# A change to a kernel

A Trainium2 kernel in Tile. Each change is traced through the code before it is run; then its result is given, and at the end why.

## The inputs

From the reference program:

~~~python
D_MODEL = 1024
BATCH = 1
SEQ = 512
DEPTH = 1
CHUNK = 64
Q_BLOCK = 128
EPS = 1e-6
D_FF = 2816
N_MOD = 9
GDN_HEADS = 4
GDN_DK = 128
GDN_DV = 128
CONV_K = 4
MLA_HEADS = 4
MLA_NOPE = 128
MLA_ROPE = 64
MLA_V = 128
MLA_Q_LORA = 384
MLA_KV_LORA = 256
ROPE_BASE = 10000.0
GDN_WIDTH = GDN_HEADS * GDN_DV
MLA_WIDTH = MLA_HEADS * MLA_V
MIX_WIDTH = GDN_WIDTH + MLA_WIDTH
IN_SPLITS = (GDN_HEADS * GDN_DK,
             GDN_HEADS * GDN_DK,
             GDN_WIDTH,
             GDN_WIDTH,
             GDN_HEADS,
             GDN_HEADS,
             MLA_Q_LORA,
             MLA_KV_LORA,
             MLA_ROPE)
N_IN = sum(IN_SPLITS)
IN_OFFSETS = tuple(int(o) for o in np.cumsum(IN_SPLITS)[:-1])
kernel_name = "hybrid_gdn_mla_macaron_adaln_block"
~~~

The reference program's inputs, by name, type and shape:

~~~text
x: float32 [1, 512, 1024]
c: float32 [1, 1024]
positions: int32 [1, 512]
w_ada: float32 [1, 1024, 9216]
b_ada: float32 [1, 9216]
ffn1_w_in: float32 [1, 1024, 5632]
ffn1_w_out: float32 [1, 2816, 1024]
w_in: float32 [1, 1024, 2760]
gdn_conv_w: float32 [1, 4, 1536]
gdn_a_log: float32 [1, 4]
gdn_dt_bias: float32 [1, 4]
gdn_norm_w: float32 [1, 128]
mla_q_norm_w: float32 [1, 384]
mla_w_uq: float32 [1, 384, 768]
mla_kv_norm_w: float32 [1, 256]
mla_w_ukv: float32 [1, 256, 1024]
qkn_q_nope: float32 [1, 128]
qkn_q_rope: float32 [1, 64]
qkn_k_nope: float32 [1, 128]
qkn_k_rope: float32 [1, 64]
mla_out_norm_w: float32 [1, 128]
w_out: float32 [1, 1024, 1024]
ffn2_w_in: float32 [1, 1024, 5632]
ffn2_w_out: float32 [1, 2816, 1024]
~~~

## The kernel

This version passes the check below. Parts that the changes do not touch are left out, as marked.

~~~python
import math
from contextlib import contextmanager
import numpy as np
import concourse.bass as bass
import concourse.tile as tile
from concourse import mybir
from concourse.masks import make_identity
from concourse._compat import with_exitstack
F32 = mybir.dt.float32
F32R = mybir.dt.float32r
I32 = mybir.dt.int32
AF = mybir.ActivationFunctionType
ALU = mybir.AluOpType
AX = mybir.AxisListType
P = 128
NT = 512
D = 1024
KT = D // P
NB = NT // P
DFF = 2816
FT = DFF // P
EPS = 1e-6
HALF = NT // 2
KPARTS = ((0, 8), (8, 8), (16, 6))
PLAIN = 4
STEPS = {0: "up0", 1: "up1", 3: "s2", 4: "s3", 6: "s1", 9: "s4", 12: "gate1"}
def drain(*gens):
    gens = list(gens)
    while gens:
        for g in list(gens):
            if next(g, "end") == "end":
                gens.remove(g)
class Side:
    def __init__(self, wide=1):
        self.todo, self.open, self.wide, self.at = [], [], wide, 0
    def add(self, *gens):
        self.todo.extend(gens)
    def step(self, n=1):
        for _ in range(n):
            while len(self.open) < self.wide and self.todo:
                self.open.append(self.todo.pop(0))
            if not self.open:
                return
            self.at %= len(self.open)
            if next(self.open[self.at], "end") == "end":
                self.open.pop(self.at)
            else:
                self.at += 1
    def flush(self):
        while self.open or self.todo:
            self.step()
class Rates:
    def __init__(self, sides, rates):
        self.sides, self.rates, self.at = sides, rates, 0
    def step(self, n=1):
        self.at += n
        for side, r in zip(self.sides, self.rates):
            side.step(int(self.at * r + .01) - int((self.at - n) * r + .01))
class Block:
    def __init__(self, ctx, tc, ins, out):
        self.ctx, self.tc, self.nc, self.ins, self.out = ctx, tc, tc.nc, ins, out
        self.cp = ctx.enter_context(tc.tile_pool(name="cp", bufs=1))
        self.sp = ctx.enter_context(tc.tile_pool(name="sp", bufs=4))
        self.wp = ctx.enter_context(tc.tile_pool(name="wp", bufs=4))
        self.slots = ctx.enter_context(tc.tile_pool(name="slots", bufs=56))
        self.late = None
        self.psa = ctx.enter_context(tc.tile_pool(name="psa", bufs=3, space=bass.MemoryType.PSUM))
        self.psb = ctx.enter_context(tc.tile_pool(name="psb", bufs=5, space=bass.MemoryType.PSUM))
# ... lines 69 to 72 left out
    def name(self, s):
        self.n += 1
        return f"{s}{self.n}"
    def slot(self, dt=F32, s="s", late=False):
        pool = self.slots if not (late and self.late) else self.late
        return pool.tile([P, NT], dt, tag="slot", name=self.name(s))
    def const(self, shape, dt=F32, s="c"):
        n = self.name(s)
        return self.cp.tile(shape, dt, tag=n, name=n)
    def small(self, w, s="m", bufs=4):
        return self.sp.tile([P, w], F32, tag=f"{s}{w}", name=self.name(s), bufs=bufs)
    def acc(self):
        return self.psa.tile([P, NT], F32, tag="a", name=self.name("pa"))
    def aux(self):
        return self.psb.tile([P, NT], F32, tag="b", name=self.name("pb"))
    def load(self, dst, src):
        return self.nc.sync.dma_start(dst, src)
    @contextmanager
    def traced(self):
        every = self.nc.cur_bb.bb.instructions
        last, found = every[-1], []
        yield found
        found += every[next(k for k in reversed(range(len(every))) if every[k] is last) + 1:]
    def follow(self, ins, name):
        self.tc.add_manual_dep(ins, name, mybir.DependencyInfo(
            mybir.DependencyClass.NoSync, mybir.DependencyReason.DATA), reason="issue order")
    @contextmanager
    def in_order(self):
        with self.traced() as block:
            yield
        self.ends = {}
        for i in block:
            if i.engine in self.ends:
                self.follow(i, self.ends[i.engine])
            self.ends[i.engine] = i.name
    @contextmanager
    def matmuls_in_order(self, after=None):
        self.loose = set()
        with self.traced() as block:
            yield
        for i in block:
            if i.engine == mybir.EngineType.PE and i.name not in self.loose:
                if after:
                    self.follow(i, after)
                after = i.name
        self.last_mm = after
    @contextmanager
    def behind(self):
        ends = self.ends
        with self.traced() as block:
            yield
        for i in block:
            if i.engine in ends:
                self.follow(i, ends[i.engine])
    def table(self, *args, **kw):
        ins = self.nc.scalar.activation(*args, **kw).ins
        if self.tabled:
            self.follow(ins, self.tabled)
        self.tabled = ins.name
# ... lines 132 to 147 left out
    def split_w(self, raw, hi, lo):
        self.nc.scalar.copy(hi, raw)
        self.nc.vector.tensor_tensor(out=lo, in0=raw, in1=hi.bitcast(F32), op=ALU.subtract)
    def w_tiles(self):
        t = lambda dt, tag: self.wp.tile([P, 8, P], dt, tag=tag, name=self.name(tag))
        return t(F32, "wr"), t(F32R, "wh"), t(F32R, "wl")
    def unit(self, src, kts=8):
        raw, hi, lo = self.w_tiles()
        self.load(raw[:, :kts, :], src.rearrange("(k p) f -> p k f", p=P))
        self.split_w(raw[:, :kts, :], hi[:, :kts, :], lo[:, :kts, :])
        return hi, lo
    def unit_wide(self, src):
        raw, hi, lo = self.w_tiles()
        self.load(raw.rearrange("p (k e) f -> p k (e f)", k=4), src.rearrange("(k p) f -> p k f", p=P))
        self.split_w(raw, hi, lo)
        half = lambda w, e: w.rearrange("p (k e) f -> p k e f", k=4)[:, :, e, :]
        return [(half(hi, e), half(lo, e)) for e in range(2)]
    def unit_krab(self):
        w = self.ins["w_in"][0]
        raw, hi, lo = self.w_tiles()
        self.nc.gpsimd.memset(raw[:, :, 72:], 0.0)
        self.load(raw[:, :, 0:64], w[:, 2696:2760].rearrange("(k p) f -> p k f", p=P))
        self.load(raw[:, :, 64:72], w[:, 2048:2056].rearrange("(k p) f -> p k f", p=P))
        self.split_w(raw, hi, lo)
        return hi, lo
# ... lines 173 to 175 left out
        def up(w1, f0, f1):
            for f in range(f0, f1):
                cols(w1, f * P)
                cols(w1, DFF + f * P)
# ... lines 180 to 195 left out
    def prefetch(self, n):
        while len(self.ready) < n and self.specs:
            self.ready.append(self.specs.pop(0)())
    def next_unit(self, ahead=1):
        self.prefetch(1 + ahead)
        return self.ready.pop(0)
    def mm3(self, out, wh, wl, xh, xl, start, stop):
        mm = self.nc.tensor.matmul
        mm(out, wh, xh, start=start, stop=False)
        mm(out, wh, xl, start=False, stop=False)
        mm(out, wl, xh, start=False, stop=stop)
    def dense(self, p, unit, xs, ts=slice(0, NT), k0=0, k1=KT, last=KT - 1, off=0):
        hi, lo = unit
        for k in range(k0, k1):
            xh, xl = xs[k + off]
            self.mm3(p[:, ts], hi[:, k, :], lo[:, k, :], xh[:, ts], xl[:, ts], k + off == 0, k + off == last)
# ... lines 212 to 242 left out
        def raw(b, j):
            pt = self.aux()
            for t in range(4):
                nc.tensor.transpose(pt[:, t * P:(t + 1) * P], self.xtok[b][j][:, t * P:(t + 1) * P], self.ident)
            nc.vector.tensor_copy(xall[:, 4 * j:4 * j + 4, b * P:(b + 1) * P], pt.rearrange("p (t c) -> p t c", t=4))
        tiles = [(b, j) for b in range(NB) for j in range(2)]
# ... lines 249 to 259 left out
        def columns(kt, sg, pg):
            k = slice(kt, kt + 1)
            for m in range(2):
                nc.tensor.matmul(pg[:, 256 + m:257 + m], sg[:, m * P:m * P + P], self.sel4, start=True, stop=True)
            nc.vector.tensor_tensor(out=self.c1[:, k], in0=pg[:, 256:257], in1=self.vT[:, k], op=ALU.add)
            nc.vector.scalar_tensor_tensor(out=self.c2[:, k], in0=pg[:, 257:258], scalar=1.0, in1=self.vT[:, 8 + kt:9 + kt],
                                           op0=ALU.add, op1=ALU.add)
        def weights(kt):
            raw, hi, lo = loads[kt][1]
            self.split_w(raw[:, :6, :], hi[:, :6, :], lo[:, :6, :])
            return hi, lo
# ... lines 271 to 317 left out
    def phase0_load(self, kt):
        a1, win = self.ins["w_ada"][0], self.ins["ffn1_w_in"][0]
        a = self.p0.tile([P, KT, 2, P], F32, tag="ar", name=self.name("ar"))
        w = self.w_tiles()
        def ada():
            for m in range(2):
                self.load(a[:, :, m, :], a1[:, m * D + kt * P:m * D + (kt + 1) * P].rearrange("(k p) n -> p k n", p=P))
        ada()
        self.loaded = self.load(w[0][:, :6, :].rearrange("p (m j) f -> p m (j f)", m=2),
                  win[kt * P:(kt + 1) * P, :].rearrange("p (m f) -> p m f", m=2)[:, :, :384])
        return a, w
    def phase0_cols(self, kt, a):
        nc = self.nc
        pg = self.aux()
        for q in range(4):
            for e in range(2):
                kc = 2 * q + e
                nc.tensor.matmul(pg[32 * q:32 * q + 32, :256], self.sc[:, kc:kc + 1].to_broadcast([P, 32]),
                                 a[:, kc], start=(e == 0), stop=(e == 1), tile_position=(0, 32 * q))
        sg = self.slot(s="sg")[:, :256]
        nc.scalar.copy(sg, pg[:, :256])
        return sg, pg
    def new_h(self):
        self.h = [(self.slot(F32R, "hh"), self.slot(F32R, "hl")) for _ in range(KT)]
    def rstd_diag(self, v):
        return self.diag(self.rms_cols(v, v.shape[1], D))
    def diag(self, r):
        nc = self.nc
        n = r.shape[1]
        dg = self.slot(s="dg")
        for i in range(n):
            nc.vector.tensor_scalar(out=dg[:, i * P:(i + 1) * P], in0=self.ident, scalar1=r[:, i:i + 1], scalar2=None,
                                    op0=ALU.mult)
        return dg
    def spread_diag(self, dg, n):
        nc = self.nc
        pr = self.aux()
        nc.tensor.matmul(pr[:, :n * P], self.ones, dg[:, :n * P], start=True, stop=True)
        rb = self.slot(s="rb")
        nc.scalar.copy(rb[:, :n * P], pr[:, :n * P])
        return rb
# ... lines 359 to 361 left out
        def low(kt, t):
            hh, hl = self.h[kt]
            nc.vector.scalar_tensor_tensor(out=hl[:, ts], in0=t, scalar=shift[:, kt:kt + 1],
                                           in1=hh[:, ts].bitcast(F32), op0=ALU.add, op1=ALU.subtract)
# ... lines 366 to 375 left out
    def square_in(self, t, ts, acc):
        nc = self.nc
        w = ts.stop - ts.start
        if t == 0:
            nc.scalar.activation(acc[:, ts], self.xT[t][:, ts], AF.Square)
            return
        sq = self.slot(s="sq")
        nc.scalar.activation(sq[:, :w], self.xT[t][:, ts], AF.Square)
        eng = nc.gpsimd if w < NT and ts.start == 0 else nc.vector
        eng.tensor_tensor(out=acc[:, ts], in0=acc[:, ts], in1=sq[:, :w], op=ALU.add)
    def norm_half(self, half, acc, j, keep=False):
        ts = slice(half * HALF, half * HALF + HALF)
        dg = self.rstd_diag(self.colsum(acc[:, ts]))
        yield
        rb = self.spread_diag(dg, HALF // P)
        for k in range(0, KT, 2):
            self.modulate(range(k, k + 2), ts, rb, self.mod[j + 1], self.mod[j], self.tm if keep else None)
            yield
# ... lines 394 to 408 left out
    def colsum(self, sq):
        nc = self.nc
        n = sq.shape[1] // P
        pc = self.aux()
        for b in range(n):
            nc.tensor.matmul(pc[:, b:b + 1], sq[:, b * P:(b + 1) * P], self.ones[:, 0:1], start=True, stop=True)
        return pc[:, :n]
    def rms_cols(self, v, n, width):
        nc = self.nc
        ve = self.small(n, "ve")
        nc.vector.tensor_scalar(out=ve, in0=v, scalar1=1.0 / width, scalar2=EPS, op0=ALU.mult, op1=ALU.add)
        return self.rsqrt(ve, n)
    def ada_rest(self, groups, late=False):
# ... lines 422 to 424 left out
        def pair(kc, o):
            src = a1[kc * P:(kc + 2) * P, o:o + NT]
            if late:
                a = [self.slot(s="ar") for _ in range(2)]
                for e in range(2):
                    self.load(a[e], src[e * P:(e + 1) * P])
                return a
            a = self.early.tile([P, 2, NT], F32, tag="ar", name=self.name("ar"), bufs=3)
            self.load(a, src.rearrange("(k p) n -> p k n", p=P))
            return [a[:, e] for e in range(2)]
        for g in groups:
            accs = []
            for c in range(4 * g, min(4 * g + 4, 14)):
                acc = self.slot(s="aa") if late else self.early.tile([P, NT], F32, tag="aa", name=self.name("aa"), bufs=6)
                for kc in range(0, KT, 2):
# ... lines 440 to 445 left out
                    yield
                    if waiting and kc in (2, 4):
                        if next(waiting, "end") == "end":
                            waiting = None
# ... lines 450 to 456 left out
    def ada_columns(self, g, accs):
# ... lines 458 to 469 left out
        col = self.const([P, 4 * n], s="mod")
        src = pt.rearrange("p (s q) -> p s q", s=4)[:, :, 0:32 * n:32]
        bias = self.vT[:, 16 + 16 * g:16 + 16 * g + 4 * n].rearrange("p (q s) -> p s q", s=4)
        nc.vector.tensor_tensor(out=col.rearrange("p (q s) -> p s q", s=4), in0=src, in1=bias, op=ALU.add)
        for h in range(n // 2):
            j = 2 + 2 * g + h
            part = col[:, 8 * h:8 * h + 8]
            if j in (4, 7):
                nc.vector.tensor_scalar(out=part, in0=part, scalar1=1.0, scalar2=None, op0=ALU.add)
            if j in (2, 8):
                nc.vector.tensor_scalar(out=part, in0=part, scalar1=0.5, scalar2=None, op0=ALU.mult)
            self.mod[j] = part
    def glu(self, pg, pu, late=False):
        nc = self.nc
        s = self.slot(s="sg")
        nc.scalar.activation(s, pg, AF.Silu)
        a = self.slot(s="af")
        nc.vector.tensor_tensor(out=a, in0=s, in1=pu, op=ALU.mult)
        ah, al = self.slot(F32R, "ah", late), self.slot(F32R, "al", late)
        nc.scalar.copy(ah, a)
        nc.vector.tensor_tensor(out=al, in0=a, in1=ah.bitcast(F32), op=ALU.subtract)
        return ah, al
    def proj(self, p=None):
        u = self.next_unit()
        p = p or self.acc()
        self.dense(p, u, self.h)
        return p
    def late_enter(self, n):
        self.late_pool = self.tc.tile_pool(name="late", bufs=n)
        self.late = self.late_pool.__enter__()
    def late_exit(self):
        self.late_pool.__exit__(None, None, None)
        self.late = None
    def ffn1(self):
        with self.tc.tile_pool(name="p0", bufs=3) as self.p0:
            with self.in_order():
                pu = self.phase0()
        self.late_pool = self.tc.tile_pool(name="early", bufs=4)
        self.early = self.late_pool.__enter__()
        with self.behind():
            act = [self.glu(pu[f], pu[3 + f]) for f in range(3)]
        side, consts = Side(), Side()
        side.add(self.ada_rest((0, 1)))
        consts.add(self.mixer_consts())
        def units(f0, f1):
            for f in range(f0, f1):
                ps = []
                for _ in range(2):
                    u, p = self.next_unit(), self.acc()
                    for k in (0, 4):
                        self.dense(p, u, self.h, k0=k, k1=k + 4)
                    side.step()
                    ps.append(p)
                side.step(1)
                consts.step()
                act.append(self.glu(*ps, f >= 17))
        with self.behind():
            units(3, 6)
# ... lines 528 to 533 left out
    def down(self, act, gate, norm):
        nc = self.nc
        accum = self.slot(s="na")
        full, ha, hb = slice(0, NT), slice(0, HALF), slice(HALF, NT)
        def finish(t, ts, p):
            nc.vector.scalar_tensor_tensor(out=self.xT[t][:, ts], in0=p[:, ts], scalar=gate[:, t:t + 1],
                                           in1=self.xT[t][:, ts], op0=ALU.mult, op1=ALU.add)
            self.square_in(t, ts, accum)
        def parts(t, ts, units=None, fine=False):
            p = self.acc()
            for i, (k0, n) in enumerate(KPARTS):
                u = units[i] if units else self.next_unit()
                if fine:
                    self.dense(p, u, act, ts, 0, 4, FT - 1, k0)
                    yield
                self.dense(p, u, act, ts, 4 if fine else 0, n, FT - 1, k0)
                yield
            finish(t, ts, p)
# ... lines 552 to 554 left out
        for t in range(last):
            if t == 1:
                self.masks()
            for i, _ in enumerate(parts(t, full)):
                side.step((2, 1, 2)[i])
        side.flush()
        drain(parts(last, ha))
        units = [self.next_unit(ahead=0) for _ in KPARTS]
        with self.matmuls_in_order():
            drain(parts(last + 1, ha, units))
            self.new_h()
            na = self.norm_half(0, accum, norm)
            for i, _ in enumerate(parts(last + 1, hb, units, True)):
                if i in (1, 3, 4):
                    next(na, None)
                if i % 2:
                    self.prefetch(i // 2 + 1)
            for i, _ in enumerate(parts(last, hb)):
                drain(na)
                self.prefetch(3)
        return self.norm_half(1, accum, norm)
    def store(self, t, blocks):
        nc = self.nc
        b0, n = blocks[0], len(blocks)
        p = self.aux()
        for i, b in enumerate(blocks):
            nc.tensor.transpose(p[:, i * P:(i + 1) * P], self.xT[t][:, b * P:(b + 1) * P], self.ident)
        o = self.slot(s="o")
        nc.scalar.copy(o[:, :n * P], p[:, :n * P])
        self.load(self.out[0][b0 * P:(b0 + n) * P, t * P:(t + 1) * P].rearrange("(b p) n -> p b n", p=P),
                  o[:, :n * P].rearrange("p (b n) -> p b n", b=n))
    def ffn2(self, nb):
        with self.tc.tile_pool(name="ws", bufs=1) as self.ws:
            ps = self.first_units(3, nb, 2, (7, 18, 15))
            with self.in_order():
                self.ffn2_rest(ps)
    def token_sums(self, k, which):
        nc, v = self.nc, self.nc.vector
        a, b = self.tm[k], self.tm[k + 4]
        lo, hi = slice(0, HALF), slice(HALF, NT)
        shift = self.mod[6][:, k + 4:k + 5]
        stt = v.scalar_tensor_tensor
        if which == 0:
            self.tv[k] = t = self.slot(s="tv")
            v.tensor_tensor(out=t[:, lo], in0=a[:, lo], in1=a[:, hi], op=ALU.subtract)
            stt(out=t[:, hi], in0=b[:, hi], scalar=shift, in1=t[:, lo], op0=ALU.add, op1=ALU.add)
            names = ("t1", "t2")
        else:
            old, t = self.tv[k], self.slot(s="tv")
            stt(out=t[:, lo], in0=b[:, hi], scalar=self.dsh[:, k:k + 1], in1=a[:, hi], op0=ALU.add, op1=ALU.subtract)
            stt(out=t[:, hi], in0=b[:, lo], scalar=shift, in1=old[:, hi], op0=ALU.add, op1=ALU.subtract, reverse1=True)
            names = ("t3", "t4")
        fh, fl = self.slot(F32R, "fh"), self.slot(F32R, "fl")
        for name, part in zip(names, (lo, hi)):
            self.T[name].append((fh[:, part], fl[:, part]))
        nc.scalar.copy(fh, t)
        yield
        v.tensor_tensor(out=fl, in0=t, in1=fh.bitcast(F32), op=ALU.subtract)
    def pair_tasks(self, f, base, add):
        nc, v, w = self.nc, self.nc.vector, self.ins["ffn2_w_in"][0]
        r = {}
        flat = lambda t: t.rearrange("p k f -> p (k f)")
        A, B = slice(0, NT), slice(NT, 2 * NT)
        def tiles(names, tags, dt, bufs):
            for n, tag in zip(names, tags):
                r[n] = self.ws.tile([P, 2 * NT], dt, tag=tag, name=self.name(tag), bufs=bufs)
        def load():
            for n, c in (("g", f * P), ("u", DFF + f * P)):
                t = self.wp.tile([P, 8, P], F32, tag="wr", name=self.name("wr"))
                self.load(t, w[:, c:c + P].rearrange("(k p) f -> p k f", p=P))
                r[n] = flat(t)
        def sums():
            tiles(("x", "y"), ("sx", "sy"), F32, 1)
            v.tensor_tensor(out=r["y"][:, A], in0=r["g"][:, A], in1=r["g"][:, B], op=ALU.add)
            v.tensor_tensor(out=r["x"][:, A], in0=r["u"][:, A], in1=r["g"][:, A], op=ALU.add)
        def sums2():
            v.scalar_tensor_tensor(out=r["x"][:, B], in0=r["y"][:, A], scalar=-1.0, in1=r["u"][:, A], op0=ALU.mult,
                                   op1=ALU.subtract)
            v.tensor_tensor(out=r["y"][:, B], in0=r["u"][:, B], in1=r["x"][:, B], op=ALU.subtract)
        def hi(name, src, part=slice(0, 2 * NT)):
            def go():
                if name == "g1":
                    r["g1h"], r["g1l"] = self.slot(F32R, "gh"), self.slot(F32R, "gl")
                elif name == "y":
                    tiles(("yh", "yl"), ("yh", "yl"), F32R, 2)
                else:
                    for e in "hl":
                        r[name + e] = flat(self.wp.tile([P, 8, P], F32R, tag="w" + e, name=self.name("w" + e)))
                nc.scalar.copy(r[name + "h"], r[src][:, part])
            return go
        def lo(name, src, part=slice(0, 2 * NT)):
            def go():
                v.tensor_tensor(out=r[name + "l"], in0=r[src][:, part], in1=r[name + "h"].bitcast(F32), op=ALU.subtract)
            return go
        def early_copy(name, part):
            def go():
                if name not in r:
                    r[name] = self.slot(s=name)
                nc.scalar.copy(r[name][:, part], r["A"][:, :HALF])
            return go
        L, H = slice(0, HALF), slice(HALF, NT)
        def both():
            v.tensor_tensor(out=r["cc"], in0=r["cc"], in1=r["BC"], op=ALU.add)
        def gate0():
            v.tensor_tensor(out=r["uc"][:, H], in0=r["uc"][:, L], in1=r["BC"][:, H], op=ALU.add)
            nc.scalar.activation(r["uc"][:, H], r["uc"][:, H], AF.Silu, scale=-1.0)
        def gate1():
            nc.scalar.activation(r["cc"][:, H], r["cc"][:, H], AF.Silu, scale=-1.0)
        def act1():
            v.tensor_tensor(out=r["cc"][:, H], in0=r["cc"][:, H], in1=r["A"][:, :HALF], op=ALU.mult)
        def act0():
            v.tensor_tensor(out=r["cc"][:, L], in0=r["cc"][:, L], in1=r["uc"][:, H], op=ALU.mult)
            r["ah"] = self.slot(F32R, "ah")
            nc.scalar.copy(r["ah"], r["cc"])
        def act_low():
            al = self.slot(F32R, "al")
            v.tensor_tensor(out=al, in0=r["cc"], in1=r["ah"].bitcast(F32), op=ALU.subtract)
            self.act.append((r["ah"], al))
        r["do"] = dict(load=load, sums=sums, sums2=sums2)
        for n, src, part in (("u", "u", slice(0, 2 * NT)), ("x", "x", slice(0, 2 * NT)), ("y", "y", slice(0, 2 * NT)), ("g1", "g", B)):
            r["do"][n] = hi(n, src, part), lo(n, src, part)
        for at, go in ((-11, load), (-7, sums), (-5, sums2), (-6, hi("u", "u")), (-4, lo("u", "u")), (-4, hi("x", "x")),
                       (-3, lo("x", "x")), (-3, hi("y", "y")), (-2, lo("y", "y")), (-1, hi("g1", "g", B)),
                       (0, lo("g1", "g", B)), (1, early_copy("cc", L)), (4, early_copy("uc", L)), (7, early_copy("cc", H)),
                       (8, both), (9, gate1), (11, act1), (13, gate0), (15, act0), (16, act_low)):
            if base > 0 or at > 0:
                add(base + at, go)
        return r
    def product(self, r, what):
        if "A" not in r:
            r["A"], r["BC"] = self.aux(), self.aux()
        L, H = slice(0, HALF), slice(HALF, NT)
        b = lambda k0, ts: [(self.h[k][0][:, ts], self.h[k][1][:, ts]) for k in range(k0, k0 + 4)]
        out, w, part, xs, start, stop = {
            "up0": (r["A"][:, L], "u", 0, b(0, L), True, False), "up1": (r["BC"][:, L], "u", 1, b(4, L), True, True),
            "s2": (r["A"][:, L], "x", 1, self.T["t2"], False, False), "s3": (r["BC"][:, H], "x", 0, self.T["t3"], True, False),
            "s1": (r["A"][:, L], "y", 0, self.T["t1"], False, False), "s4": (r["A"][:, L], "y", 1, b(4, H), False, True),
            "gate1": (r["BC"][:, H], "g1", 0, self.T["t4"], False, True)}[what]
        mm, kw = self.nc.tensor.matmul, dict(skip_group_check=True)
        for k, (xh, xl) in enumerate(xs):
            c = slice(part * NT + k * P, part * NT + k * P + P)
            wh, wl = r[w + "h"][:, c], r[w + "l"][:, c]
            mm(out, wh, xh, start=start and k == 0, stop=False, **kw)
            mm(out, wh, xl, start=False, stop=False, **kw)
            mm(out, wl, xh, start=False, stop=stop and k == 3, **kw)
    def ffn2_rest(self, ps):
        nc = self.nc
        self.act, self.tv = [], [None] * 4
        self.T = {n: [] for n in ("t1", "t2", "t3", "t4")}
        sh = self.mod[6]
        self.dsh = self.const([P, 4], s="dsh")
        nc.vector.tensor_tensor(out=self.dsh, in0=sh[:, 4:8], in1=sh[:, 0:4], op=ALU.subtract)
        w2 = self.ins["ffn2_w_out"][0]
        gate = self.mod[8]
        full = slice(0, NT)
        tasks, fill = {}, {}
        add = lambda at, go: tasks.setdefault(at, []).append(go)
        n = FT - PLAIN
        stop = 7 * (n - 1)
        pairs = [self.pair_tasks(PLAIN + j, 7 * j, add) for j in range(n)]
        def tick(to):
            for at in sorted(t for t in tasks if t <= to):
                for go in tasks.pop(at):
                    go()
        def finish(t, ts, p):
            nc.vector.scalar_tensor_tensor(out=self.xT[t][:, ts], in0=p[:, ts], scalar=gate[:, t:t + 1],
                                           in1=self.xT[t][:, ts], op0=ALU.mult, op1=ALU.add)
        def down(k0, m, start, rate):
            r, first = {}, None
            def load(i):
                raw, hi, lo = self.w_tiles()
                self.load(raw.rearrange("p (k e) f -> p k (e f)", k=4),
                          w2[k0 * P:(k0 + m) * P, 2 * i * P:(2 * i + 2) * P].rearrange("(k p) f -> p k f", p=P))
                r[i] = raw, hi, lo
            def low(i):
                raw, hi, lo = r[i]
                nc.vector.tensor_tensor(out=lo, in0=raw, in1=hi.bitcast(F32), op=ALU.subtract)
            def k_step(t, k):
                if k == 0:
                    r["p"] = self.acc()
                half = lambda w: w.rearrange("p (k e) f -> p k e f", k=4)[:, k, t % 2, :]
                _, hi, lo = r[t // 2]
                xh, xl = self.act[k0 + k]
                self.mm3(r["p"], half(hi), half(lo), xh, xl, k == 0, k == m - 1)
                if k == m - 1:
                    p = r["p"]
                    add(at(t * m + k) + 1, lambda: finish(t, full, p))
            at = lambda i: start + int(i / rate)
            for i in range(KT // 2):
                s = at(2 * m * i)
                do = [lambda i=i: load(i), lambda i=i: nc.scalar.copy(r[i][1], r[i][0]), lambda i=i: low(i)]
                if s < 4:
                    first = do
                    continue
                for a, go in zip((8, 4, 3), do):
                    add(s - a, go)
            for t in range(KT):
                for k in range(m):
                    fill.setdefault(at(t * m + k), []).append(lambda t=t, k=k: k_step(t, k))
            return first
        d0 = down(0, 4, 1, 1.3)
        for c in (1, 2):
            down(4 * c, 4, 28 * c + 10, 32 / 28)
        down(12, 4, 94, 1.28)
        w1 = self.ins["ffn2_w_in"][0]
        def raw(i):
            t = self.wp.tile([P, 8, P], F32, tag="wr", name=self.name("wr"))
            c = (i % 2) * DFF + (i // 2) * P
            self.load(t, w1[:, c:c + P].rearrange("(k p) f -> p k f", p=P))
            return t
        raws, split, accs = {}, {3: self.next_unit(ahead=0)}, {0: ps[0], 1: ps[1], 2: ps[2]}
        def unit_split(i):
            hi, lo = (self.wp.tile([P, 8, P], F32R, tag=t, name=self.name(t)) for t in ("wh", "wl"))
            nc.scalar.copy(hi, raws[i])
            split[i] = hi, lo
            yield
            nc.vector.tensor_tensor(out=lo, in0=raws[i], in1=hi.bitcast(F32), op=ALU.subtract)
        def glu(f):
            s = self.slot(s="sg")
            nc.scalar.activation(s, accs[2 * f], AF.Silu)
            a = self.slot(s="af")
            nc.vector.tensor_tensor(out=a, in0=s, in1=accs[2 * f + 1], op=ALU.mult)
            ah, al = self.slot(F32R, "ah"), self.slot(F32R, "al")
            nc.scalar.copy(ah, a)
            self.act.append((ah, al))
            yield
            nc.vector.tensor_tensor(out=al, in0=a, in1=ah.bitcast(F32), op=ALU.subtract)
        def products(i):
            accs[i] = self.aux() if i == 3 else self.acc()
            self.dense(accs[i], split[i], self.h)
        def of(go):
            if isinstance(go, tuple):
                go[0]()
                yield
                go[1]()
            else:
                go()
        do, do1 = pairs[0]["do"], pairs[1]["do"]
        T = lambda i: self.token_sums(i % 4, i // 4)
        for i in (4, 5, 6, 7):
            raws[i] = raw(i)
        steps = [T(0), T(1), T(2), unit_split(4), glu(0), (products, 3), T(3), unit_split(5), (do["load"],), (products, 4), T(4),
                 glu(1), unit_split(6), T(5), (products, 5), of(do["sums"]), of(do["sums2"]), unit_split(7), (d0[0],), T(6),
                 of(do["u"]), glu(2), (products, 6), of(do["x"]), (do1["load"],), T(7), of(do["y"]), of(tuple(d0[1:])),
                 (products, 7), glu(3), of(do["g1"])]
        waiting = None
        for g in steps:
            if isinstance(g, tuple):
                g[0](*g[1:])
                continue
            next(g, None)
            if waiting:
                next(waiting, None)
            waiting = g
        next(waiting, None)
        k0, m = 16, 6
        units, ends = {}, {}
        def unit_load(t):
            raw = self.wp.tile([P, 8, P], F32, tag="wr", name=self.name("wr"))[:, :m, :]
            self.load(raw, w2[k0 * P:(k0 + m) * P, t * P:(t + 1) * P].rearrange("(k p) f -> p k f", p=P))
            units[t] = [raw]
        def unit_hi(t):
            units[t] += [self.wp.tile([P, 8, P], F32R, tag=w, name=self.name(w))[:, :m, :] for w in ("wh", "wl")]
            nc.scalar.copy(units[t][1], units[t][0])
        def unit_lo(t):
            raw, hi, lo = units[t]
            nc.vector.tensor_tensor(out=lo, in0=raw, in1=hi.bitcast(F32), op=ALU.subtract)
        def steps_of(t, a, b, ts=full):
            if a == 0 and t not in ends:
                ends[t] = self.aux() if t == 3 else self.acc()
            self.dense(ends[t], units[t][1:], self.act[k0:], ts, a, b, m - 1)
        for t, s in enumerate((stop - 5, stop - 3, stop - 1, stop + 1)):
            add(s, lambda t=t: unit_load(t))
        for t, s in enumerate((stop, stop + 2, stop + 4, stop + 6)):
            add(s, lambda t=t: unit_hi(t))
            add(s + 1, lambda t=t: unit_lo(t))
        last = {stop + 2: (0, 0, 2), stop + 4: (0, 2, 4), stop + 5: (1, 0, 2), stop + 7: (1, 2, 4), stop + 8: (2, 0, 2),
                stop + 10: (2, 2, 4), stop + 11: (0, 4, 5)}
        for s in range(0, stop + 13):
            tick(s)
            for j in range(n):
                if s - 7 * j in STEPS:
                    self.product(pairs[j], STEPS[s - 7 * j])
            for go in fill.pop(s, []):
                go()
            if s in last:
                steps_of(*last[s])
        assert not fill
        for t in range(4, KT):
            unit_load(t)
# ... lines 845 to 869 left out
        for half in range(2):
# ... lines 871 to 873 left out
            if half == 0:
                self.store(t - 1, range(NB))
            else:
                self.store(t, range(2))
        self.store(t, range(2, 4))
    def bc(self, col, n, w=P):
        return col.unsqueeze(2).to_broadcast([col.shape[0], n, w])
    def mixer_consts(self):
# ... lines 882 to 885 left out
        with self.tc.issue_after(self.loaded.ins):
            self.load(cw[:48, :], ins["gdn_conv_w"][0].rearrange("j (t p) -> (j t) p", p=P))
            self.load(pos_i, ins["positions"].rearrange("o (b p) -> (o b) p", p=P))
            row = 48
            self.vcol = {}
            for name, n in (("mla_q_norm_w", 3), ("mla_kv_norm_w", 2), ("gdn_norm_w", 1), ("qkn_q_nope", 1),
                            ("qkn_k_nope", 1), ("mla_out_norm_w", 1)):
                self.load(cw[row:row + n, :], ins[name].rearrange("o (t p) -> (o t) p", p=P))
                self.vcol[name] = row
                row += n
            o = 0
            for name, n in (("gdn_a_log", 4), ("gdn_dt_bias", 4), ("qkn_q_rope", 64), ("qkn_k_rope", 64)):
                self.load(vb[:, o:o + n], ins[name][0].partition_broadcast(P))
                o += n
        self.alog, self.dtb, self.gqr, self.gkr = vb[:, 0:4], vb[:, 4:8], vb[:, 8:72], vb[:, 72:136]
# ... lines 901 to 913 left out
        for i in range(32):
            nc.gpsimd.memset(fr[:, i:i + 1], float(np.float32(10000.0 ** (-i / 32.0))))
        ang = self.slot(s="ang")[:, :P]
        av = ang.rearrange("p (b i) -> p b i", b=NB)
# ... lines 918 to 924 left out
        for nm, gain, sc in (("q", self.gqr, 192.0 ** -0.5), ("k", self.gkr, 1.0)):
            both = self.slot(s="rope").rearrange("p (e b c) -> p e b c", e=2, b=NB)
            c, s = both[:, 0], both[:, 1]
            for j in range(2):
                gj = gain[:, 32 * j:32 * j + 32].unsqueeze(1).to_broadcast([P, NB, 32])
                go = gain[:, 32 - 32 * j:64 - 32 * j].unsqueeze(1).to_broadcast([P, NB, 32])
                nc.vector.scalar_tensor_tensor(out=c[:, :, 32 * j:32 * j + 32], in0=cv, scalar=sc, in1=gj, op0=ALU.mult,
                                               op1=ALU.mult)
                nc.vector.scalar_tensor_tensor(out=s[:, :, 32 * j:32 * j + 32], in0=sv, scalar=sc if j else -sc, in1=go,
                                               op0=ALU.mult, op1=ALU.mult)
            self.rope_c[nm], self.rope_s[nm] = c, s
# ... lines 936 to 938 left out
    def masks(self):
        nc = self.nc
        tile = self.slot(s="mk")
        room = iter([tile[:, i * P:(i + 1) * P] for i in range(4)])
        g = nc.gpsimd
        self.emask = next(room)
        g.memset(self.emask, 0.0)
        g.affine_select(out=self.emask, in_=self.emask, pattern=[[1, P]], compare_op=ALU.is_ge, fill=-200.0, base=0,
                        channel_multiplier=-1)
        self.triu = next(room)
# ... lines 949 to 968 left out
    def sincos(self, ang):
# ... lines 970 to 1012 left out
        return cos, sin
    def split(self, src, nm):
        nc = self.nc
        hi, lo = self.slot(F32R, nm + "h"), self.slot(F32R, nm + "l")
        nc.scalar.copy(hi, src)
        nc.vector.tensor_tensor(out=lo, in0=src, in1=hi.bitcast(F32), op=ALU.subtract)
        return hi, lo
    def mul(self, out, a, b, eng=None):
        (eng or self.nc.vector).tensor_tensor(out=out, in0=a, in1=b, op=ALU.mult)
    def dense_units(self, n, side, steps, finish):
        for i in range(n):
            u, p = self.next_unit(), self.acc()
            for k in range(0, 8, 2):
                self.dense(p, u, self.h, k0=k, k1=k + 2)
                side.step(steps)
            finish(i, p)
# ... lines 1029 to 1035 left out
        def gather(ps):
            parts, acc = [], None
            for p in ps:
                parts.append(self.split(p, "lat"))
                sq = self.slot(s="lsq")
                nc.scalar.activation(sq, p, AF.Square)
                if acc is None:
                    acc = sq
                else:
                    nc.vector.tensor_tensor(out=acc, in0=acc, in1=sq, op=ALU.add)
            return parts, acc
# ... lines 1047 to 1093 left out
    def up_mm(self, parts, ws, width, b):
        p = self.acc()
        ts = slice(b * P, (b + 1) * P)
        for kt, (wh, wl) in enumerate(ws):
            xh, xl = parts[kt]
            self.mm3(p[:, :width], xh[:, ts], xl[:, ts], wh[:, :width], wl[:, :width], kt == 0, kt == len(parts) - 1)
        return p
    def up(self, lat, ws, width):
        parts, r = lat
        out = [[None, None] for _ in range(NB)]
        for g in range(2):
            for b in range(NB):
                p = self.up_mm(parts, ws[g], width, b)
                t = self.slot(s="upo")
                self.nc.scalar.activation(t[:, :width], p[:, :width], AF.Copy, scale=r[:, b:b + 1])
                out[b][g] = t
                yield
        return out
# ... lines 1112 to 1126 left out
    def gates(self):
# ... lines 1128 to 1130 left out
        t4 = lambda x: x.rearrange("p (b h) -> p b h", b=NB)
# ... lines 1132 to 1171 left out
        self.rG = self.rows(self.G)
    def rows(self, col):
        nc = self.nc
        pt = self.aux()
        for b in range(NB):
            nc.tensor.transpose(pt[:4, b * P:(b + 1) * P], col[:, 4 * b:4 * b + 4], self.ident)
        r = self.slot(F32R, "rw")
        nc.gpsimd.memset(r[:64, :].bitcast(F32), 0.0)
        nc.scalar.copy(r[:4, :], pt[:4, :])
        nc.vector.tensor_tensor(out=r[32:36, :], in0=pt[:4, :], in1=r[:4, :].bitcast(F32), op=ALU.subtract)
        return r
    def spread(self, rows, h):
        p = self.aux()
        self.nc.tensor.matmul(p, self.sel[:, h, :], rows[:64, :], start=True, stop=True)
        return p
    def decay(self, h):
        nc = self.nc
        pr = self.spread(self.rG, h)
        d = self.slot(s="ed")
        for p in range(NB):
            nc.vector.scalar_tensor_tensor(out=d[:, p * P:(p + 1) * P], in0=pr[:, p * P:(p + 1) * P],
                                           scalar=self.G[:, 4 * p + h:4 * p + h + 1], in1=self.emask,
                                           op0=ALU.subtract, op1=ALU.min)
        self.table(d, d, AF.Exp)
        return d
    def conv(self, p, ct):
        nc = self.nc
        a = self.slot(s="cv", late=True)
        wj = lambda j: self.cwT[:, 12 * j + ct:12 * j + ct + 1]
        nc.scalar.activation(a, p, AF.Copy, scale=wj(3))
        for d in range(1, 4):
            nc.vector.scalar_tensor_tensor(out=a[:, d:], in0=p[:, :NT - d], scalar=wj(3 - d), in1=a[:, d:], op0=ALU.mult,
                                           op1=ALU.add)
        return a
    def token_major(self, ft, p):
        pt = self.aux()
        for h in range(4):
            self.nc.tensor.transpose(pt[:, h * P:(h + 1) * P], ft[h][:, p * P:(p + 1) * P], self.ident)
        return pt
# ... lines 1211 to 1237 left out
    def delta_q(self, qT):
        ss = yield from self.squares(qT)
        self.oe = self.const([P, 16], s="oe")
        self.nc.vector.tensor_scalar(out=self.oe, in0=ss, scalar1=EPS, scalar2=float(P) * EPS, op0=ALU.add, op1=ALU.mult)
        yield
    def by_pairs(self, dst, h, ed, kh, x):
        nc = self.nc
        pa = self.aux()
        for p in range(NB):
            ps = slice(p * P, (p + 1) * P)
            nc.tensor.matmul(pa[:, ps], kh[:, ps], x[:, ps], start=True, stop=True)
        for p in range(NB):
            ps = slice(p * P, (p + 1) * P)
            nc.vector.scalar_tensor_tensor(out=dst[p][:, h * P:(h + 1) * P], in0=pa[:, ps],
                                           scalar=self.kc[:, 4 * p + h:4 * p + h + 1], in1=ed[:, ps],
                                           op0=ALU.mult, op1=ALU.mult)
    def delta_a(self, kT):
        self.at = [self.slot(s="at") for _ in range(NB)]
        self.ed = []
        for h in range(4):
            self.ed.append(self.decay(h))
            yield
            self.by_pairs(self.at, h, self.ed[h], kT[h], kT[h])
            yield
    def delta_qk(self, kT, qT):
        self.qT, self.qk = qT, [self.slot(s="qk") for _ in range(NB)]
        for h in range(4):
            self.by_pairs(self.qk, h, self.ed[h], kT[h], qT[h])
            yield
    def base_blocks(self):
        nc, v = self.nc, self.nc.vector
        a_d = self.dp.tile([16, 4, 32, 32], F32, tag="a_d", name="a_d")
        t_d = self.dp.tile([16, 8, 16, 16], F32, tag="t_d", name="t_d")
# ... lines 1271 to 1304 left out
    def inverse(self, p):
# ... lines 1306 to 1308 left out
        at = self.at[p]
        def flip(src):
            t = self.slot(s="T")
            nc.vector.transpose(out=t, in_=src)
            return t
# ... lines 1314 to 1318 left out
        py = self.aux()
# ... lines 1320 to 1331 left out
        py, y = self.aux(), self.slot(s="Y")
# ... lines 1333 to 1355 left out
        py, y = self.aux(), self.slot(s="Y")
# ... lines 1357 to 1466 left out
    def head_squares(self, o, ss):
        sq = self.slot(s="hn")
        self.nc.scalar.activation(sq, o, AF.Square)
        self.nc.vector.tensor_reduce(out=ss, in_=sq.rearrange("p (h d) -> p h d", h=4), axis=AX.X, op=ALU.add)
    def head_scale(self, o, r):
        on = self.slot(s="on")
        h4 = lambda x: x.rearrange("p (h d) -> p h d", h=4)
        self.mul(h4(on), h4(o), self.bc(r, 4))
        return on
    def head_tiles(self, tiles, gain):
        pt = self.aux()
        for b in range(NB):
            self.nc.tensor.transpose(pt[:, b * P:(b + 1) * P], tiles[b], self.ident)
        t = self.slot(s="nT")
        self.nc.scalar.activation(t, pt, AF.Copy, scale=gain)
        return t
# ... lines 1483 to 1568 left out
    def rope(self, out, x, c, s):
        nc = self.nc
        n = math.prod(x.shape[1:])
        like = lambda t: (t[:, :n].rearrange("p (b h c) -> p b h c", h=x.shape[2], c=64) if len(x.shape) == 4 else
                          t[:, :n].rearrange("p (h c) -> p h c", c=64))
        v1, v2 = like(self.slot(s="rt1")), like(self.slot(s="rt2"))
        nc.vector.tensor_tensor(out=v1, in0=x, in1=c, op=ALU.mult)
        for j in range(2):
            a, b = slice(32 * j, 32 * j + 32), slice(32 - 32 * j, 64 - 32 * j)
            nc.vector.tensor_tensor(out=v2[..., a], in0=x[..., b], in1=s[..., a], op=ALU.mult)
        nc.vector.tensor_tensor(out=out, in0=v1, in1=v2, op=ALU.add)
# ... lines 1580 to 1602 left out
        both = 2 * n <= NT
# ... lines 1604 to 1646 left out
    def mixer(self, nb):
        nc, tc = self.nc, self.tc
        lat = self.latents(nb)
        self.dp = self.ctx.enter_context(tc.tile_pool(name="dp", bufs=1, space=bass.MemoryType.DRAM))
# ... lines 1651 to 1655 left out
        def z_done(i, p):
            z = self.slot(s="z")
            nc.scalar.copy(z, p)
            self.zT.append(z)
        def conv_done(ct0, dst):
            def f(i, p):
                dst.append(self.conv(p, ct0 + i))
            return f
        def silu(tiles):
            for t in tiles:
                self.table(t, t, AF.Silu)
# ... lines 1667 to 1669 left out
        def prepared():
            self.qrT, self.qnT, self.knT = [], [], []
            while self.q is None:
                yield
            yield from self.prep_q(self.q)
            while self.kv is None:
                yield
            k, v = self.kv
            yield from self.prep_k(k)
            att.wide = 2
            att.add(*(self.attend(i, g, v) for g in range(2) for i in range(NB)))
# ... lines 1681 to 1684 left out
        def bases():
            yield from self.base_blocks()
            inv = Side(wide=4)
            inv.add(*(self.inverse(p) for p in range(NB)))
            while inv.open or inv.todo:
                inv.step()
                yield
# ... lines 1692 to 1697 left out
        def solving():
            solves = Side(wide=2)
            solves.add(*(self.solve(p, vT) for p in range(NB)))
            while solves.open or solves.todo:
                solves.step(2)
                yield
# ... lines 1704 to 1708 left out
        def others():
            while att.open or att.todo:
                att.step()
                yield
            fill.add(self.out_attended())
# ... lines 1714 to 1721 left out
        def loosely(side, n):
            with self.traced() as block:
                side.step(n)
            self.loose.update(i.name for i in block)
# ... lines 1726 to 1741 left out
                    def half():
                        while len(gated.todo) + len(gated.open) > 2:
                            yield
                        yield from self.out_half(0, accum)
# ... lines 1746 to 1788 left out
def tile_block(ctx, tc, ins, out):
    k = Block(ctx, tc, ins, out)
    k.plan_units()
    k.setup()
    act = k.ffn1()
    nb = k.down(act, k.mod[2], 3)
    nb = k.mixer(nb)
    k.late_exit()
    k.ffn2(nb)
_INS = ['x', 'c', 'positions', 'w_ada', 'b_ada', 'ffn1_w_in', 'ffn1_w_out', 'w_in', 'gdn_conv_w', 'gdn_a_log',
        'gdn_dt_bias', 'gdn_norm_w', 'mla_q_norm_w', 'mla_w_uq', 'mla_kv_norm_w', 'mla_w_ukv', 'qkn_q_nope',
        'qkn_q_rope', 'qkn_k_nope', 'qkn_k_rope', 'mla_out_norm_w', 'w_out', 'ffn2_w_in', 'ffn2_w_out']
def kernel(**inputs):
# ... lines 1802 to 1806 left out
    for name in _INS:
        a = _np.ascontiguousarray(inputs[name])
        arrays[f"in_{name}"] = a
        ins[name] = nc.dram_tensor(f"in_{name}", a.shape, mybir.dt.from_np(a.dtype), kind="ExternalInput").ap()
    out = nc.dram_tensor("out_x", (1, NT, D), F32, kind="ExternalOutput").ap()
# ... lines 1812 to 1816 left out
~~~

## The check

Each version is built for the chip and then run in the instruction-level simulator with its race detector on. The run must end, and the outputs must be finite and agree with the reference within bounds. A version can fail by a data race, a semaphore race, a deadlock, NaN or inf, wrong values, a read of memory that it has not written, or a refusal by the build. The simulator fills memory that was never written with NaN and refuses most reads of bytes that still belong to an earlier tile. Tile gives a tile its slot at its first write; tiles of one tag take their slots in the order in which the code first writes them, while other ready work may be reordered; a deadlock over slots is found when the kernel is built.

## Change 1, to the kernel above

~~~diff
--- before.py
+++ after.py
@@ -618,19 +618,23 @@
         def tiles(names, tags, dt, bufs):
             for n, tag in zip(names, tags):
                 r[n] = self.ws.tile([P, 2 * NT], dt, tag=tag, name=self.name(tag), bufs=bufs)
+        rows = lambda c, k0, n: w[k0 * P:(k0 + n) * P, c:c + P].rearrange("(k p) f -> p k f", p=P)
+        cg, cu = f * P, DFF + f * P
         def load():
-            for n, c in (("g", f * P), ("u", DFF + f * P)):
+            tiles(("x",), ("sx",), F32, 2)
+            for n, c in (("g", cg), ("u", cu)):
                 t = self.wp.tile([P, 8, P], F32, tag="wr", name=self.name("wr"))
-                self.load(t, w[:, c:c + P].rearrange("(k p) f -> p k f", p=P))
+                self.load(t, rows(c, 0, 8))
                 r[n] = flat(t)
+            self.load(r["x"][:, A].rearrange("p (k f) -> p k f", k=4), rows(cu, 0, 4))
         def sums():
-            tiles(("x", "y"), ("sx", "sy"), F32, 1)
-            v.tensor_tensor(out=r["y"][:, A], in0=r["g"][:, A], in1=r["g"][:, B], op=ALU.add)
-            v.tensor_tensor(out=r["x"][:, A], in0=r["u"][:, A], in1=r["g"][:, A], op=ALU.add)
+            for n, k0 in (("x", 0), ("g", 4)):
+                nc.gpsimd.dma_start(r[n][:, A].rearrange("p (k f) -> p k f", k=4), rows(cg, k0, 4), accum_op=ALU.add)
         def sums2():
-            v.scalar_tensor_tensor(out=r["x"][:, B], in0=r["y"][:, A], scalar=-1.0, in1=r["u"][:, A], op0=ALU.mult,
+            v.scalar_tensor_tensor(out=r["x"][:, B], in0=r["g"][:, A], scalar=-1.0, in1=r["u"][:, A], op0=ALU.mult,
                                    op1=ALU.subtract)
-            v.tensor_tensor(out=r["y"][:, B], in0=r["u"][:, B], in1=r["x"][:, B], op=ALU.subtract)
+        def sums3():
+            v.tensor_tensor(out=r["u"][:, A], in0=r["u"][:, B], in1=r["x"][:, B], op=ALU.subtract)
         def hi(name, src, part=slice(0, 2 * NT)):
             def go():
                 if name == "g1":
@@ -670,14 +674,14 @@
             al = self.slot(F32R, "al")
             v.tensor_tensor(out=al, in0=r["cc"], in1=r["ah"].bitcast(F32), op=ALU.subtract)
             self.act.append((r["ah"], al))
-        r["do"] = dict(load=load, sums=sums, sums2=sums2)
-        for n, src, part in (("u", "u", slice(0, 2 * NT)), ("x", "x", slice(0, 2 * NT)), ("y", "y", slice(0, 2 * NT)), ("g1", "g", B)):
+        r["do"] = dict(load=load, sums=sums, sums2=sums2, sums3=sums3)
+        for n, src, part in (("u", "u", slice(0, 2 * NT)), ("x", "x", slice(0, 2 * NT)), ("y", "g", slice(0, 2 * NT)), ("g1", "u", A)):
             r["do"][n] = hi(n, src, part), lo(n, src, part)
-        for at, go in ((-11, load), (-7, sums), (-5, sums2), (-6, hi("u", "u")), (-4, lo("u", "u")), (-4, hi("x", "x")),
-                       (-3, lo("x", "x")), (-3, hi("y", "y")), (-2, lo("y", "y")), (-1, hi("g1", "g", B)),
-                       (0, lo("g1", "g", B)), (1, early_copy("cc", L)), (4, early_copy("uc", L)), (7, early_copy("cc", H)),
+        for at, go in ((-10, load), (-9, sums), (-5, hi("u", "u")), (-4, lo("u", "u")), (-4, sums2), (-3, hi("x", "x")), (-3, sums3),
+                       (-2, lo("x", "x")), (-1, hi("y", "g")), (0, lo("y", "g")), (0, hi("g1", "u", A)),
+                       (1, lo("g1", "u", A)), (1, early_copy("cc", L)), (4, early_copy("uc", L)), (7, early_copy("cc", H)),
                        (8, both), (9, gate1), (11, act1), (13, gate0), (15, act0), (16, act_low)):
-            if base > 0 or at > 0:
+            if base > 0 and not (base == 7 and at < -8) or at > 1:
                 add(base + at, go)
         return r
     def product(self, r, what):
@@ -688,8 +692,8 @@
         out, w, part, xs, start, stop = {
             "up0": (r["A"][:, L], "u", 0, b(0, L), True, False), "up1": (r["BC"][:, L], "u", 1, b(4, L), True, True),
             "s2": (r["A"][:, L], "x", 1, self.T["t2"], False, False), "s3": (r["BC"][:, H], "x", 0, self.T["t3"], True, False),
-            "s1": (r["A"][:, L], "y", 0, self.T["t1"], False, False), "s4": (r["A"][:, L], "y", 1, b(4, H), False, True),
-            "gate1": (r["BC"][:, H], "g1", 0, self.T["t4"], False, True)}[what]
+            "s1": (r["A"][:, L], "y", 0, self.T["t1"], False, False), "s4": (r["A"][:, L], "g1", 0, b(4, H), False, True),
+            "gate1": (r["BC"][:, H], "y", 1, self.T["t4"], False, True)}[what]
         mm, kw = self.nc.tensor.matmul, dict(skip_group_check=True)
         for k, (xh, xl) in enumerate(xs):
             c = slice(part * NT + k * P, part * NT + k * P + P)
@@ -793,10 +797,10 @@
         T = lambda i: self.token_sums(i % 4, i // 4)
         for i in (4, 5, 6, 7):
             raws[i] = raw(i)
-        steps = [T(0), T(1), T(2), unit_split(4), glu(0), (products, 3), T(3), unit_split(5), (do["load"],), (products, 4), T(4),
-                 glu(1), unit_split(6), T(5), (products, 5), of(do["sums"]), of(do["sums2"]), unit_split(7), (d0[0],), T(6),
-                 of(do["u"]), glu(2), (products, 6), of(do["x"]), (do1["load"],), T(7), of(do["y"]), of(tuple(d0[1:])),
-                 (products, 7), glu(3), of(do["g1"])]
+        steps = [T(0), T(1), T(2), unit_split(4), glu(0), (products, 3), T(3), unit_split(5), (do["load"],), (do["sums"],), (products, 4), T(4),
+                 glu(1), unit_split(6), T(5), (products, 5), unit_split(7), (d0[0],), of(do["sums2"]), T(6),
+                 of(do["u"]), glu(2), of(do["sums3"]), (products, 6), of(do["x"]), (do1["load"],), (do1["sums"],), T(7), of(do["y"]),
+                 of(tuple(d0[1:])), (products, 7), glu(3), of(do["g1"])]
         waiting = None
         for g in steps:
             if isinstance(g, tuple):
~~~

### Trace

1. Hunks in diff order.
 - `load`: now first calls `tiles(("x",), ("sx",), F32, 2)`; after the two `wr` loads it also loads `u` rows 0..3 into `x[:, A]`.
 - `sums`: two VectorE adds become two `nc.gpsimd.dma_start(..., accum_op=ALU.add)`, into `x[:, A]` and `g[:, A]`. Tag `sy` disappears.
 - `sums2` reads `g[:, A]` for `y[:, A]`; a new `sums3` writes `u[:, A]`.
 - `r["do"]`: gains `sums3`; "y" now reads `g` whole, "g1" reads `u` part `A`.
 - Task list: new offsets, and the filter becomes `base > 0 and not (base == 7 and at < -8) or at > 1`.
 - `product`: s4 takes `g1` part 0, gate1 takes `y` part 1.
 - `steps`: new order for pair 0; `do1["sums"]` is added.

2. Algebra. Write g0, g1, u0, u1 for the halves. Old: yA = g0+g1, xA = u0+g0, xB = -(g0+g1)-u0, yB = u1-xB. New: `x[:, A]` is u0 plus `rows(cg, 0, 4)` = u0+g0. `g[:, A]` plus `rows(cg, 4, 4)` is g0+g1. xB is unchanged, and `u[:, A]` = u1-xB equals the old yB. "y" high/low therefore holds (g0+g1, g1) and "g1" holds the total. s1 uses y part 0, gate1 uses y part 1 (g1), s4 uses the total. The products receive the same operands as before.

3. Legality of the accumulating DMAs. They are issued from GpSimd; the Trainium skill's DMA page ties accumulate to the software path, which is that engine. Source and destination are both fp32, so there is no cast. The destination is `[P, 4, 128]` with partitions in dim 0. That page also warns that nothing holds the bytes between an accumulate's read and its write. The earlier writers of `x[:, A]` and `g[:, A]` are the sync loads in `load`; Tile records the write-after-write on those tiles and makes the Pool DMA wait on the load's semaphore. The two accumulates touch different tiles.

4. Is `u[:, A]` overwritten by `sums3` before its old value is consumed? In `steps`, `of(do["u"])` runs the high copy; `glu(2)` then triggers its low half; `of(do["sums3"])` follows. `sums2` comes earlier still. For later pairs: hi u at -5, lo u at -4, sums2 at -4, sums3 at -3. All readers are traced earlier, so the write waits for them.

5. Rest of the `steps` order for pair 0. `of(do["x"])` runs hi x, `T(7)` triggers lo x, `of(do["y"])` runs hi y, `of(tuple(d0[1:]))` triggers lo y, `of(do["g1"])` runs hi g1, and the closing `next(waiting, None)` runs lo g1. Everything up to lo g1 is thus done for pair 0 outside the task list.

6. Space and new tag counts. `sx` goes from 1 to 2 buffers of 2*512*4 = 4096 bytes, and `sy` (4096 bytes) goes away: 8192 before and after. `yh`/`yl` have 2 buffers. Pair j uses y from -1 to 12, and pair j+2 first writes at 14-1 = 13, so the longer use fits. An x tile lives from -10 to -2, at most two at a time with pairs 7 apart.

7. Can the `wr` tag (4 slots) deadlock, now that `u` lives until +1? The `in_order` block chains each engine in code order.
 - In `steps`, `do1["load"]` finds g0, u0 and the `d0` raw live. Its second `wr` tile waits for lo y of pair 0, which needs only older loads.
 - At step 4 pair 2 loads with g1, u1 and `d0` raw 1 live; raw 1's low part runs at 4 on VectorE and frees the slot.
 - At step 5 `d0` load 2 waits for lo y of pair 1 at 7; its copy comes at 9.
 - Middle: at 32 pair 6 waits for a release at 35 (lo y of pair 5, or raw 30's low part); hi u for pair 6 is at 37.
 - End: n = 18, stop = 119. `unit_load` at 118 waits for lo y at 119, the one at 120 for lo g1 at 120.
 In each case the releasing reader is ahead of every consumer of the blocked load, so no cycle appears.

8. The filter, evaluated by hand. Python reads it as `(base > 0 and not (base == 7 and at < -8)) or at > 1`.
 - base 7: at -10 and -9 are dropped; `steps` runs those as `do1["load"]` and `do1["sums"]`. Everything else is kept.
 - base 14 and up, to 119: all kept.
 - base 0: only at > 1 is kept. Entries at 0 and below were run by `steps`. Entries at exactly 1 are two: `(1, lo("g1", "u", A))`, also run by `steps`, and `(1, early_copy("cc", L))`.

9. Who else runs `early_copy("cc", L)` for pair 0? `r["do"]` holds load, sums, sums2, sums3, u, x, y and g1 only, and `steps` draws only from it. The old filter `base > 0 or at > 0` kept at = 1 for base 0. Under the new one the copy is lost for pair 0.

10. Following pair 0 from there.
 - Step 0: "up0" fills `A[:, L]`. Step 1: "up1" fills `BC[:, L]`. No copy happens at 1.
 - Step 4: `early_copy("uc", L)` makes and fills `uc[:, L]`.
 - Step 7: `early_copy("cc", H)` finds no "cc" in `r`, takes `self.slot(s="cc")` and writes only columns 256..511.
 - Step 8: `both` runs `v.tensor_tensor(out=r["cc"], in0=r["cc"], in1=r["BC"], op=ALU.add)` over all 512 columns.
 Columns 0..255 of `cc` have no writer before this read. The slot comes from a pool of 56 used throughout, so those bytes are either an earlier tile's or never written. By the check's text, the simulator refuses most reads of the one and fills the other with NaN; this tile wrote neither.

11. Does the lost copy also upset slots or names? Dropping a write removes no release another instruction needs, since `A` and `cc` keep their other accessors. `r["cc"]` exists by step 7, so no KeyError arises. Construction of the kernel runs through.

12. Weighing. The algebra, the accumulating DMAs, the overwrite of `u[:, A]` and the `wr` slots hold up. The certain fault is the filter's `at > 1`: on every schedule pair 0's `both` reads the unwritten left half of `cc`. It is met before any output value can be compared. The forecast is a failure by reading bytes that this tile never wrote; NaN on the way is the lesser alternative.

Verdict before the run: it reads memory that it has not written, or goes out of bounds (chance of passing: 3 in 100).

### Result

The version read memory that it had not written, or went out of bounds.

~~~text
RuntimeError: Attempt to read data for sbuf tensor cc1439_7106 (id: 1147) accessed memory that's potentially conflicting with
  - tv1383_6835 (line 78, id: 1098)
~~~

## Trying a fix

Steps 9 and 10 found this fault. Tile `cc1439_7106` (id 1147) is pair 0's `cc`; its unwritten left half still holds `tv1383_6835` (id 1098), the refused alternative. The repair restores only the copy at 1, since `steps` already runs `lo("g1", "u", A)`.

~~~diff
--- before.py
+++ after.py
@@ -680,7 +680,7 @@
         for at, go in ((-10, load), (-9, sums), (-5, hi("u", "u")), (-4, lo("u", "u")), (-4, sums2), (-3, hi("x", "x")), (-3, sums3),
                        (-2, lo("x", "x")), (-1, hi("y", "g")), (0, lo("y", "g")), (0, hi("g1", "u", A)),
-                       (1, lo("g1", "u", A)), (1, early_copy("cc", L)), (4, early_copy("uc", L)), (7, early_copy("cc", H)),
+                       (1 if base else 0, lo("g1", "u", A)), (1, early_copy("cc", L)), (4, early_copy("uc", L)), (7, early_copy("cc", H)),
                        (8, both), (9, gate1), (11, act1), (13, gate0), (15, act0), (16, act_low)):
-            if base > 0 and not (base == 7 and at < -8) or at > 1:
+            if base > 0 and not (base == 7 and at < -8) or at > 0:
                 add(base + at, go)
         return r
~~~

Pair 0 keeps exactly its tasks above 0, so `A[:, L]` reaches `cc[:, L]` at step 1, before `s2` accumulates at step 3 and `both` reads at step 8. Its `lo g1` moves to 0 and is dropped, so it runs once. Other pairs keep their offsets, and no tile is added. What remains is a fault the early stop hid, in the accumulating loads; step 3 counts against that, so passing is likely. Chance of passing: 89 in 100.

The patched version passed the check.

The run confirms that restoring pair 0's copy at 1 is enough; it was not run on a chip. The patch cures the fault: `cc[:, L]` is written before `both` reads it, and `lo g1` still runs once for pair 0. It gives up nothing of the change. By the code `steps` is another place: drop `lo g1` there and keep its entry at 1 (not run). No run tested the hunks apart.

## Why change 1 failed

The check's text gives the rule: most reads of bytes that still belong to an earlier tile are refused, and the message shows this one among them, so every column that `both` reads needs a writer first. Before the change `lo("g1", "g", B)` stood at 0 and `early_copy("cc", L)` at 1, so for base 0 the bound `at > 0` dropped the one and kept the other. By the code a chip would be harmed too: `act0` and `act_low` pass the stale half into `self.act` (not run).

The trace in hindsight. Steps 8 to 10 decided it, and they hold: they evaluated the filter for base 0, found the two entries at offset 1, and followed the lost one to `both`. The result settles step 10's choice between "an earlier tile's or never written": an earlier tile's. The patched version keeps the accumulating DMAs, the `sx` count of 2 and every offset but that of pair 0's `lo g1` entry, which `steps` runs. It passed, so the doubts of steps 2 to 7 close in the simulator; that settles nothing about the accumulates on a chip. Step 3 takes Tile's tracking of the accumulating DMA from its general contract, without a printed line.

To carry over. When a filter splits a schedule between a hand-run part and a task list by offset, evaluate it for every entry at the boundary offset and confirm each dropped entry is run by the other part. Here two entries shared offset 1 and only one was run by hand.
